# A change to a kernel

A Trainium2 kernel in raw Bass. Each change is traced through the code before it is run; then its result is given, and at the end why.

## The inputs

From the reference program:

~~~python
D_MODEL = 1024
BATCH = 1
SEQ = 256
DEPTH = 1
HEAD_DIM = 64
SWA_HEADS = 8
SWA_KV_HEADS = 2
SWA_WINDOW = 128
SWA_BLOCK = 128
MOBA_HEADS = 8
MOBA_BLOCK = 256
MOBA_TOPK = 3
MOBA_Q_CHUNK = 16
N_EXPERTS = 64
TOP_K = 8
N_GROUPS = 8
TOPK_GROUPS = 4
EXPERT_FF = 256
SHARED_FF = 256
ROUTED_SCALE = 2.5
DISPATCH_BLOCK = 128
DEEPNORM_ALPHA = (2.0 * DEPTH) ** 0.25
DEEPNORM_BETA = (8.0 * DEPTH) ** -0.25
LN_EPS = 1e-5
NEG_INF = -1e30
SWA_Q_W = SWA_HEADS * HEAD_DIM
SWA_KV_W = SWA_KV_HEADS * HEAD_DIM
MOBA_W = MOBA_HEADS * HEAD_DIM
IN_COLS = SWA_Q_W + 2 * SWA_KV_W + 3 * MOBA_W + 2 * D_MODEL
kernel_name = "hybrid_swa_moba_gated_moe_deepnorm"
F32 = jnp.float32
_drawn_inputs = setup_inputs
def setup_inputs(seed: int = 0) -> dict:
    key = jax.random.key(seed)
    ks = jax.random.split(key, 18)
    D, L, E, F = D_MODEL, DEPTH, N_EXPERTS, EXPERT_FF
    nrm = jax.random.normal
    col_scale = np.ones((IN_COLS,), np.float32)
    va0 = SWA_Q_W + SWA_KV_W
    col_scale[va0:va0 + SWA_KV_W] = DEEPNORM_BETA
    vb0 = SWA_Q_W + 2 * SWA_KV_W + 2 * MOBA_W
    col_scale[vb0:vb0 + MOBA_W] = DEEPNORM_BETA
    return {
        "x": nrm(ks[0], (BATCH, SEQ, D), F32),
        "w_in": nrm(ks[1], (L, D, IN_COLS), F32) * (D ** -0.5) * jnp.asarray(col_scale),
        "swa_sinks": nrm(ks[2], (L, SWA_HEADS), F32) * 0.5,
        "w_branch_swa": nrm(ks[3], (L, SWA_Q_W, D), F32) * (SWA_Q_W ** -0.5) * DEEPNORM_BETA,
        "w_branch_moba": nrm(ks[4], (L, MOBA_W, D), F32) * (MOBA_W ** -0.5) * DEEPNORM_BETA,
        "w_out": nrm(ks[5], (L, D, D), F32) * (D ** -0.5) * DEEPNORM_BETA,
        "ln1_g": 1.0 + 0.05 * nrm(ks[6], (L, D), F32),
        "ln1_b": 0.02 * nrm(ks[7], (L, D), F32),
        "w_router": nrm(ks[8], (L, D, E), F32) * (D ** -0.5),
        "router_bias": 0.01 * nrm(ks[9], (L, E), F32),
        "w_exp_gate": nrm(ks[10], (L, E, D, F), F32) * (D ** -0.5) * DEEPNORM_BETA,
        "w_exp_up": nrm(ks[11], (L, E, D, F), F32) * (D ** -0.5) * DEEPNORM_BETA,
        "w_exp_down": nrm(ks[12], (L, E, F, D), F32) * (F ** -0.5) * DEEPNORM_BETA,
        "w_sh_gate": nrm(ks[13], (L, D, SHARED_FF), F32) * (D ** -0.5) * DEEPNORM_BETA,
        "w_sh_up": nrm(ks[14], (L, D, SHARED_FF), F32) * (D ** -0.5) * DEEPNORM_BETA,
        "w_sh_down": nrm(ks[15], (L, SHARED_FF, D), F32) * (SHARED_FF ** -0.5) * DEEPNORM_BETA,
        "ln2_g": 1.0 + 0.05 * nrm(ks[16], (L, D), F32),
        "ln2_b": 0.02 * nrm(ks[17], (L, D), F32),
    }
def setup_inputs(seed=0):
    import zlib
    import numpy as np
    out = dict(_drawn_inputs(seed))
    spreads = {}
    factors = {'swa_sinks': 8.0, 'router_bias': 2.677, 'ln2_b': 2.881}
    for name, (base, spread) in spreads.items():
        noise = np.random.default_rng([zlib.crc32(name.encode()), seed]).standard_normal(out[name].shape)
        drawn = base * np.exp(spread * noise) if base else spread * noise
        out[name] = __import__('jax').numpy.asarray(drawn.astype(out[name].dtype))
    for name, factor in factors.items():
        out[name] = (out[name] * factor).astype(out[name].dtype)
    return out
~~~

## The kernel

This version passes the check below. Parts that the changes do not touch are left out, as marked.

~~~python
from contextlib import ExitStack
import concourse.bass as bass
from concourse import mybir
F32 = mybir.dt.float32
F32R = mybir.dt.float32r
BF16 = mybir.dt.bfloat16
I32 = mybir.dt.int32
ALU = mybir.AluOpType
ACT = mybir.ActivationFunctionType
AX_X = mybir.AxisListType.X
P = 128
SEQ = 256
TILES = SEQ // P
D = 1024
KC = D // P
HEAD_DIM = 64
SWA_HEADS = 8
MOBA_HEADS = 8
N_EXPERTS = 64
N_GROUPS = 8
PER_GROUP = N_EXPERTS // N_GROUPS
TOPK_GROUPS = 4
FF = 256
ROUTED_SCALE = 2.5
ALPHA = 2.0 ** 0.25
LN_EPS = 1e-5
NEG_INF = -1e30
BIG = 3e38
IN_COLS = 4352
CHUNK = 768
N_CHUNKS = -(-IN_COLS // CHUNK)
K_COL = 512
GATE_COL = 2304
RING = 6
SLOT = 3 * KC * FF
W_UP = KC * FF
W_DOWN = 2 * KC * FF
SLOTS = 64
PAIRS = N_EXPERTS // 2
ROUNDS = SEQ // SLOTS
UNROLL = RING // 2
LOADS_PEELED = UNROLL
EXTRA = 2
LN_DVE_COLS, LN_POOL_COLS = slice(0, 768), slice(768, D)
SWA_PAIRS = SWA_HEADS // 2
HEAD_PAIRS = (SWA_HEADS + MOBA_HEADS) // 2
SLOPES = [2.0 ** (-8.0 * (i + 1) / (SWA_HEADS + MOBA_HEADS)) for i in range(SWA_HEADS + MOBA_HEADS)]
ATT_SCALE = HEAD_DIM ** -0.5
QKV_UNITS = 16
GATE_UNITS = 2 * D // P
UNITS = QKV_UNITS + GATE_UNITS
def heads_of(pair):
    if pair < SWA_PAIRS:
        return [(pair, pair), (pair + SWA_PAIRS, pair + SWA_PAIRS)]
    c = pair - SWA_PAIRS
    return [(SWA_HEADS + 2 * c + i, 2 * c + i) for i in range(2)]
def evacuated(unit):
    if unit < QKV_UNITS:
        return ("act" if unit % 2 == 0 else "dve"), unit // 2 + 1
    return "act", QKV_UNITS // 2 + unit - QKV_UNITS + 1
def block_program(nc, x, w_in, swa_sinks, w_branch_swa, w_branch_moba, w_out, ln1_g, ln1_b, w_router, router_bias,
                  w_exp_gate, w_exp_up, w_exp_down, w_sh_gate, w_sh_up, w_sh_down, ln2_g, ln2_b, out):
    with ExitStack() as ctx:
        def sem(name):
            return ctx.enter_context(nc.semaphore(name))
        bank = [ctx.enter_context(nc.psum_tensor(f"bank{i}", [P, 512], F32)) for i in range(8)]
        ring_at, h_at = 0, RING * SLOT
        const_at = h_at + TILES * D
        gates_at = const_at + 896
        work_at = gates_at + GATE_UNITS * SEQ
        sbuf_base = -(-nc.sbuf_base // 32) * 32
        sbuf_end = nc.sbuf_usable_end
        def at(name, offset, shape, dt=F32):
            n = mybir.dt.size(dt)
            for s in shape:
                n *= s
            assert sbuf_base + 4 * offset + n <= sbuf_end, name
            return nc.alloc_sbuf_tensor_at(name, [P, *shape], dt, offset=sbuf_base + 4 * offset)
# ... lines 79 to 81 left out
        before = at("before", const_at + 128, [P], BF16)
# ... lines 83 to 86 left out
        gates = at("gates", gates_at, [GATE_UNITS, SEQ])
        tables = at("tables", gates_at, [GATE_UNITS * SEQ])
        q_swa = at("q_swa", work_at, [4, SEQ])
        q_moba = at("q_moba", work_at + 1024, [4, SEQ])
        k_swa = at("k_swa", work_at + 2048, [SEQ])[:, :]
        v_swa = at("v_swa", work_at + 2304, [TILES, P])[:, :, :]
        k_moba = at("k_moba", work_at + 2560, [4, SEQ])
        v_moba = at("v_moba", work_at + 3584, [TILES, 512])
        prob = at("prob", work_at + 4608, [2, 2, 384])
        hT = at("hT", work_at + 6144, [KC, SEQ])
        dist_swa = at("dist_swa", work_at + 8192, [384])
        dist_moba = at("dist_moba", work_at + 8576, [384])
        ln1_gb = at("ln1_gb", work_at + 2560, [2, D])
        sh_silu = at("sh_silu", work_at + 3072, [2, SEQ])
        sh_hidT = at("sh_hidT", work_at + 3584, [2, SEQ])
        h_part = [at(f"h_part{i}", work_at + 1024 * i, [TILES, D], BF16) for i in range(3)]
        y_top = at("y_top", work_at + 3072, [D], F32R)
        y_rest = at("y_rest", work_at + 4096, [D], F32R)
        choiceT = [at(f"choiceT{i}", work_at + 5120 + 256 * i, [SEQ], F32R) for i in range(3)]
        choose = [at(f"choose{i}", work_at + 5888 + 128 * i, [TILES, P], BF16) for i in range(3)]
        choose_w = [at(f"choose_w{i}", work_at + 6272 + 256 * i, [TILES, P]) for i in range(3)]
        xg = at("xg", work_at + 7040, [KC, P])
        silu_sb = at("silu_sb", work_at + 8064, [FF])
        hid = at("hid", work_at + 8320, [FF])
        hidT = at("hidT", work_at + 8576, [FF])
        choice_wT = at("choice_wT", work_at + 8832, [SEQ])
        def piece(base, at, shape):
            n = 1
            for s in shape:
                n *= s
            v = base[:, at:at + n]
            if len(shape) == 2:
                v = v.rearrange("p (a b) -> p a b", b=shape[1])
            if len(shape) == 3:
                v = v.rearrange("p (a b c) -> p a b c", b=shape[1], c=shape[2])
            return v
# ... lines 123 to 166 left out
        w_in_in = [sem(f"w_in_in{c}") for c in range(N_CHUNKS)]
        kv_swa_in = sem("kv_swa_in")
        branch_in = [sem("branch_swa_in"), sem("branch_moba_in")]
        w_out_in = [sem("w_out_in0"), sem("w_out_in1")]
        shared_in, sinks_in, router_in, bias_in = sem("shared_in"), sem("sinks_in"), sem("router_in"), sem("bias_in")
        ln1_in, ln2_in = sem("ln1_in"), sem("ln2_in")
        gate_up_in = [sem(f"gate_up_in{s}") for s in range(RING)]
        down_in = [sem(f"down_in{s}") for s in range(RING)]
        out_done = sem("out_done")
        pool_step, const_ready = sem("pool_step"), sem("const_ready")
        dve_step, act_step = sem("dve_step"), sem("act_step")
        x_turned, xT_act, xT_dve = sem("x_turned"), sem("xT_act"), sem("xT_dve")
        proj_done, proj_act, proj_dve = sem("proj_done"), sem("proj_act"), sem("proj_dve")
        scores_done, biased_done, max_done, exp_done = sem("scores_done"), sem("biased_done"), sem("max_done"), sem("exp_done")
        prob_ready, prob_turned, probT_ready = sem("prob_ready"), sem("prob_turned"), sem("probT_ready")
        pv_done, att_ready = sem("pv_done"), sem("att_ready")
        branch_done, mix_ready, w_out_done = sem("branch_done"), sem("mix_ready"), sem("w_out_done")
        ln_var_ready, ln_root_ready, ln_rstd_ready, ln_norm = sem("ln_var_ready"), sem("ln_root_ready"), sem("ln_rstd_ready"), sem("ln_norm")
        ln_dve, ln_pool = sem("ln_dve"), sem("ln_pool")
        h_turned, hT_act, hT_dve = sem("h_turned"), sem("hT_act"), sem("hT_dve")
        logits_done, logit_exp = sem("logits_done"), sem("logit_exp")
        chosen_ready, lines_done, over_ready = sem("chosen_ready"), sem("lines_done"), sem("over_ready")
# ... lines 189 to 196 left out
        R_LO, R_HI, R_GU, R_T = bank[0], bank[1], bank[2], bank[3]
        acc = [bank[4], bank[5], bank[6], bank[7]]
        w_out_bank = [bank[0], bank[1], bank[6], bank[7]]
        def static_zero(*counts):
            return all(isinstance(c, int) for c in counts) and sum(counts) == 0
        def slot_gate(s):
            return ring[:, s, 0:W_UP].rearrange("p (k f) -> p k f", k=KC)
        def slot_up(s):
            return ring[:, s, W_UP:W_DOWN].rearrange("p (k f) -> p k f", k=KC)
        def slot_gate_up(s):
            return ring[:, s, 0:W_DOWN].rearrange("p (g k f) -> p k g f", g=2, k=KC)
        def slot_down(s):
            return ring[:, s, W_DOWN:SLOT].rearrange("p (c n) -> p c n", c=FF // P)
        def chunk_view(c):
            w = min(CHUNK, IN_COLS - c * CHUNK)
            return ring[:, c, 0:KC * w].rearrange("p (k n) -> p k n", k=KC), w
        block = ctx.enter_context(nc.Block())
        PER_ROUND = [len(range(s, PAIRS, UNROLL)) for s in range(UNROLL)]
        def unit_outputs():
            res = []
            for u in range(QKV_UNITS):
                b = bank[u % 2]
                if u == 0:
                    res.append((k_swa, b[:, 0:SEQ]))
                elif u == 1:
                    res.append((v_swa, b[:, 0:SEQ].rearrange("p (t n) -> p t n", t=TILES)))
                elif u < 6:
                    res.append((q_swa[:, u - 2, :], b[:, 0:SEQ]))
                elif u < 10:
                    res.append((q_moba[:, u - 6, :], b[:, 0:SEQ]))
                elif u < 14:
                    res.append((k_moba[:, u - 10, :], b[:, 0:SEQ]))
                else:
                    res.append((v_moba[:, u - 14, :], b[:, :]))
            return res
        @block.sync
        def _(sp):
            def load_gate_up(e, slot):
                sp.dma_start(slot_gate(slot), w_exp_gate[0, e].rearrange("(k p) f -> p k f", p=P)).then_inc(gate_up_in[slot], 16)
                sp.dma_start(slot_up(slot), w_exp_up[0, e].rearrange("(k p) f -> p k f", p=P)).then_inc(gate_up_in[slot], 16)
            def load_down(e, slot):
                sp.dma_start(slot_down(slot), w_exp_down[0, e].rearrange("(c p) n -> p c n", p=P)).then_inc(down_in[slot], 16)
            def load_expert(e, slot):
                load_gate_up(e, slot)
                load_down(e, slot)
            def load_pair(q, j, rnd):
                sp.wait_ge(gate_up_done, rnd * PAIRS + q - (UNROLL - 1))
                for i in range(2):
                    load_gate_up(2 * q + i, 2 * j + i)
                sp.wait_ge(down_hi, rnd * PAIRS + q - (UNROLL - 1))
                for i in range(2):
                    load_down(2 * q + i, 2 * j + i)
            sp.dma_start(h_sb[:, 0, :], x[0, 0:P, :]).then_inc(x_in[0], 16)
            w_in_v = w_in[0].rearrange("(k p) n -> p k n", p=P)
            for c in range(N_CHUNKS):
# ... lines 252 to 255 left out
                else:
                    sp.dma_start(v, w_in_v[:, :, c * CHUNK:c * CHUNK + w]).then_inc(w_in_in[c], 16)
            sp.wait_ge(proj_done, 6)
            b0 = ring[:, 0, 0:4 * D].rearrange("p (c n) -> p c n", c=4)
            for i in range(2):
                sp.dma_start(b0[64 * i:64 * i + 64], w_branch_swa[0, 256 * i:256 * i + 256].rearrange("(c p) n -> p c n", p=64)).then_inc(branch_in[0], 16)
            sp.wait_ge(proj_done, 12)
            sp.dma_start(ring[:, 1, 0:4 * D].rearrange("p (c n) -> p c n", c=4),
                         w_branch_moba[0].rearrange("(c p) n -> p c n", p=P)).then_inc(branch_in[1], 16)
            w_out_v = w_out[0].rearrange("(k p) n -> p k n", p=P)
            sp.wait_ge(proj_done, QKV_UNITS)
            sp.dma_start(ring[:, 2, :].rearrange("p (k n) -> p k n", k=6), w_out_v[:, 0:6]).then_inc(w_out_in[0], 16)
            sp.wait_ge(proj_done, QKV_UNITS + 6)
            sp.dma_start(ring[:, 3, 0:2 * D].rearrange("p (k n) -> p k n", k=2), w_out_v[:, 6:8]).then_inc(w_out_in[1], 16)
            sp.wait_ge(proj_done, QKV_UNITS + 12)
            sp.dma_start(slot_gate(4), w_sh_gate[0].rearrange("(k p) f -> p k f", p=P)).then_inc(shared_in, 16)
            sp.dma_start(slot_up(4), w_sh_up[0].rearrange("(k p) f -> p k f", p=P)).then_inc(shared_in, 16)
            sp.dma_start(slot_down(4), w_sh_down[0].rearrange("(c p) n -> p c n", p=P)).then_inc(shared_in, 16)
            sp.wait_ge(att_ready, HEAD_PAIRS)
            sp.wait_ge(proj_done, UNITS)
            for i, v in enumerate((ln1_g, ln1_b)):
                sp.dma_start(ln1_gb[:, i, :], v[0:1, :].partition_broadcast(P)).then_inc(ln1_in, 16)
# ... lines 278 to 286 left out
            def load_rest(rnd):
                turns = (PAIRS - LOADS_PEELED) // UNROLL
                with sp.Fori(1, 1 + turns) as it:
                    for j in range(UNROLL):
                        load_pair(it * UNROLL + j, j, rnd)
                for q in range(LOADS_PEELED + turns * UNROLL, PAIRS):
                    load_pair(q, q % UNROLL, rnd)
# ... lines 294 to 313 left out
        def _(pool):
            n = 0
            def step(ins):
                nonlocal n
                n += 1
                ins.then_inc(pool_step, 1)
                pool.wait_ge(pool_step, n)
            step(pool.memset(ident[:, :], 0.0))
            pool.affine_select(out=ident[:, :], in_=ident[:, :], compare_op=ALU.not_equal, fill=1.0,
                               base=0, pattern=[[-1, P]], channel_multiplier=1).then_inc(const_ready, 1)
            for dist in (dist_swa, dist_moba):
                step(pool.iota(dist[:, 0:256], [[1, 256]], base=-P, channel_multiplier=-1, allow_small_or_imprecise_dtypes=True))
                step(pool.iota(dist[:, 256:384], [[1, P]], base=0, channel_multiplier=-1, allow_small_or_imprecise_dtypes=True))
                step(pool.affine_select(out=dist[:, 0:256], in_=dist[:, 0:256], compare_op=ALU.is_ge, fill=NEG_INF,
                                        base=P, pattern=[[-1, 256]], channel_multiplier=1))
                step(pool.affine_select(out=dist[:, 256:384], in_=dist[:, 256:384], compare_op=ALU.is_ge, fill=NEG_INF,
                                        base=0, pattern=[[-1, P]], channel_multiplier=1))
            step(pool.affine_select(out=dist_swa[:, 0:256], in_=dist_swa[:, 0:256], compare_op=ALU.is_gt, fill=NEG_INF,
                                    base=0, pattern=[[1, 256]], channel_multiplier=-1))
            step(pool.memset(ones[:, :], 1.0))
            step(pool.affine_select(out=before[:, :], in_=ones[:, :], compare_op=ALU.is_gt, fill=0.0,
                                    base=0, pattern=[[1, P]], channel_multiplier=-1))
            pool.iota(place_ids[:, :], [[1, SLOTS]], base=1, channel_multiplier=0,
                      allow_small_or_imprecise_dtypes=True).then_inc(const_ready, 1)
            for l, (gb, loaded) in enumerate(((ln1_gb, ln1_in), (ln2_gb, ln2_in))):
                pool.wait_ge(loaded, 32)
                for t in range(TILES):
                    v = h_sb[:, t, LN_POOL_COLS]
                    pool.wait_ge(ln_norm, l * TILES + t + 1)
                    step(pool.tensor_tensor(v, v, gb[:, 0, LN_POOL_COLS], ALU.mult))
                    pool.tensor_tensor(v, v, gb[:, 1, LN_POOL_COLS], ALU.add).then_inc(ln_pool, 1)
                if l == 0:
                    pool.wait_ge(part_ready, 1)
                    pool.tensor_tensor(h_rem, h_sb[:, :, :], h_part[0][:, :, :], ALU.subtract).then_inc(rem_ready, 1)
                    pool.wait_ge(rem_ready, 1)
                    pool.wait_ge(part_ready, 2)
                    pool.tensor_tensor(h_part[2][:, :, :], h_rem, h_part[1][:, :, :], ALU.subtract).then_inc(part_ready, 1)
        @block.scalar
        def _(act):
            act.dma_start(h_sb[:, 1, :], x[0, P:2 * P, :]).then_inc(x_in[1], 16)
            act.dma_start(sinks, swa_sinks[0:1, :].partition_broadcast(P)).then_inc(sinks_in, 16)
            act.dma_start(bias_r, router_bias[0:1, :].partition_broadcast(P)).then_inc(bias_in, 16)
            act.dma_start(wr_sb[:, :, :], w_router[0].rearrange("(k p) e -> p k e", p=P)).then_inc(router_in, 16)
            for t in range(TILES):
                act.wait_ge(x_turned, 2 * t + 1)
                act.activation(hT[:, 0:4, t * P:(t + 1) * P], bank[4 + 2 * t][:, :].rearrange("p (k n) -> p k n", k=4),
                               ACT.Copy).then_inc(xT_act, 1)
            units = unit_outputs()
            for u in range(0, QKV_UNITS, 2):
                act.wait_ge(proj_done, u + 1)
                act.activation(units[u][0], units[u][1], ACT.Copy).then_inc(proj_act, 1)
            act.wait_ge(sinks_in, 16)
            for pr in range(HEAD_PAIRS):
                for h in range(2):
                    i = 2 * pr + h
                    act.wait_ge(max_done, i + 1)
                    for part, cols in enumerate((slice(0, 256), slice(256, 384))):
                        p_ap = prob[:, pr % 2, h, cols]
                        last = act.activation(p_ap, p_ap, ACT.Exp, bias=neg_max[:, i, part:part + 1], scale=ATT_SCALE,
                                              accum_out=row_sum[:, i, part:part + 1])
                    if pr < SWA_PAIRS:
                        head = heads_of(pr)[h][1]
                        last = act.activation(sink_exp[:, i, :], neg_max[:, i, :], ACT.Exp, bias=sinks[:, head:head + 1])
                    last.then_inc(exp_done, 1)
                for g in (2 * pr, 2 * pr + 1):
                    act.wait_ge(proj_done, QKV_UNITS + g + 1)
                    act.activation(gates[:, g, :], bank[g % 2][:, 0:SEQ], ACT.Exp, scale=-1.0).then_inc(proj_act, 1)
                for h in range(2):
                    act.wait_ge(prob_turned, 2 * pr + h + 1)
                    if pr >= 2:
                        act.wait_ge(pv_done, pr - 1)
                    act.activation(probT[:, pr % 2, h, :], bank[5 + h][:, 0:384], ACT.Copy).then_inc(probT_ready, 1)
            def load_table(function):
                act.activation(unused, ident[:, 0:1], function)
            def root(l, t):
                act.wait_ge(ln_var_ready, l * TILES + t + 1)
                act.activation(ln_root[:, t, :], ln_var[:, t, :], ACT.Sqrt).then_inc(ln_root_ready, 1)
            def take_turned_h(t, g):
                act.wait_ge(h_turned, 2 * t + g + 1)
                act.activation(hT[:, 4 * g:4 * g + 4, t * P:(t + 1) * P],
                               bank[2 + 2 * t + g][:, :].rearrange("p (k n) -> p k n", k=4), ACT.Copy).then_inc(hT_act, 1)
            def centre(l, t):
                act.wait_ge(ln_rstd_ready, l * TILES + t + 1)
                v = h_sb[:, t, LN_POOL_COLS]
                act.activation(v, v, ACT.Identity, bias=ln_shift[:, t, :], scale=ln_rstd[:, t, :]).then_inc(ln_norm, 1)
# ... lines 399 to 410 left out
            act.wait_ge(ln_pool, TILES)
            act.activation(h_part[0][:, :, :], h_sb[:, :, :], ACT.Copy).then_inc(part_ready, 1)
            act.wait_ge(logits_done, 1)
            act.activation(r_exp, bank[0][:, 0:2 * P].rearrange("p (t e) -> p t e", t=TILES)[:, :, 0:N_EXPERTS],
                           ACT.Exp, scale=-1.0).then_inc(logit_exp, 1)
            act.wait_ge(rem_ready, 1)
            act.activation(h_part[1][:, :, :], h_rem, ACT.Copy).then_inc(part_ready, 1)
            for c in range(2):
                act.wait_ge(shared_gu, c + 1)
                act.activation(sh_silu[:, c, :], bank[4 + 2 * c][:, 0:SEQ], ACT.Silu).then_inc(shared_silu, 1)
            def take_lo(n, rnd):
                act.wait_ge(gather_lo, rnd * PAIRS + n + 1)
                act.activation(xg[:, 0:4, :], R_LO[:, :].rearrange("p (k n) -> p k n", k=4), ACT.Copy).then_inc(xg_lo, 1)
            def take_turned(p, j, rnd, what):
                act.wait_ge(turned, rnd * (PAIRS + 1) + p + 2)
                if "hidden" in what:
                    last = act.activation(hidT[:, :], R_T[:, 0:FF], ACT.Copy)
                if "choice" in what:
                    if not static_zero(p + 1, rnd):
                        act.wait_ge(choice_ready, rnd * PAIRS + p + 1)
                    last = act.activation(choice_wT[:, :], R_T[:, 256:512], ACT.Copy, accum_out=place_weight[(j + 1) % UNROLL])
                last.then_inc(turned_ready, 1)
            def pair(p, j, rnd, last):
# ... lines 434 to 443 left out
                for half, (b, done) in enumerate(((R_LO, down_lo), (R_HI, down_hi))):
                    act.wait_ge(done, rnd * PAIRS + p + 1)
                    act.activation(y_top[:, 512 * half:512 * half + 512], b[:, :], ACT.Copy).then_inc(y_top_ready, 1)
            def all_pairs(rnd):
                take_lo(0, rnd)
                take_turned(-1, UNROLL - 1, rnd, "choice")
                pair(0, 0, rnd, False)
                with act.Fori(0, (PAIRS - 2) // UNROLL) as it:
                    for i in range(UNROLL):
                        pair(it * UNROLL + (1 + i), (1 + i) % UNROLL, rnd, False)
                pair(PAIRS - 1, (PAIRS - 1) % UNROLL, rnd, True)
# ... lines 455 to 464 left out
        def _(dve):
            n = 0
            def step(ins):
                nonlocal n
                n += 1
                ins.then_inc(dve_step, 1)
                dve.wait_ge(dve_step, n)
            for t in range(TILES):
                dve.wait_ge(x_turned, 2 * t + 2)
                dve.tensor_copy(hT[:, 4:8, t * P:(t + 1) * P],
                                bank[5 + 2 * t][:, :].rearrange("p (k n) -> p k n", k=4)).then_inc(xT_dve, 1)
            units = unit_outputs()
            for u in range(1, QKV_UNITS, 2):
                dve.wait_ge(proj_done, u + 1)
                dve.tensor_copy(units[u][0], units[u][1]).then_inc(proj_dve, 1)
            dve.wait_ge(sinks_in, 16)
            step(dve.tensor_scalar(sinks8, sinks, 1.0 / ATT_SCALE, None, ALU.mult))
            dve.wait_ge(const_ready, 2)
            def take_att(pr):
                att = q_swa[:, pr, :] if pr < SWA_PAIRS else q_moba[:, pr - SWA_PAIRS, :]
                dve.wait_ge(pv_done, pr + 1)
                dve.tensor_copy(att, bank[4][:, 0:SEQ]).then_inc(att_ready, 1)
            parts = (slice(0, 256), slice(256, 384))
            for pr in range(HEAD_PAIRS):
                dist = dist_swa if pr < SWA_PAIRS else dist_moba
                for h, (slope, head) in enumerate(heads_of(pr)):
                    i = 2 * pr + h
                    p_ap = prob[:, pr % 2, h, :]
# ... lines 493 to 504 left out
                    else:
                        dve.tensor_scalar(neg_max[:, i, :], row_max[:, i, :], -ATT_SCALE, None, ALU.mult).then_inc(max_done, 1)
                if pr >= 1:
                    take_att(pr - 1)
# ... lines 509 to 518 left out
                if pr == HEAD_PAIRS - 1:
                    take_att(pr)
                dve.wait_ge(proj_act, QKV_UNITS // 2 + 2 * pr + 2)
                g = gates[:, 2 * pr:2 * pr + 2, :]
                step(dve.tensor_scalar(g, g, 1.0, None, ALU.add))
# ... lines 524 to 531 left out
            def layer_norm(l, gb, loaded, banks, banks_done):
                for t in range(TILES):
# ... lines 534 to 542 left out
                    step(dve.bn_aggr(ln_mv[:, t, :], ln_stats[:, t, :]))
                    dve.tensor_scalar(ln_var[:, t, :], ln_mv[:, t, 1:2], LN_EPS, None, ALU.add).then_inc(ln_var_ready, 1)
                    if t == 0:
                        dve.wait_ge(loaded, 32)
# ... lines 547 to 560 left out
            dve.wait_ge(h_turned, 2 * TILES)
            dve.tensor_copy(hT[:, 4:8, P:SEQ], bank[5][:, :].rearrange("p (k n) -> p k n", k=4)).then_inc(hT_dve, 1)
            dve.wait_ge(logit_exp, 1)
            step(dve.tensor_scalar(r_one, r_exp, 1.0, None, ALU.add))
# ... lines 565 to 595 left out
            step(last)
            dve.tensor_scalar(chosen, expert_marked, BIG, None, ALU.is_equal).then_inc(chosen_ready, 1)
            dve.wait_ge(chosen_ready, 1)
            step(dve.tensor_tensor(masked, score, chosen, ALU.mult))
# ... lines 600 to 616 left out
            def choose_for(q, j):
                shape = [P, TILES, 2, SLOTS]
                dve.tensor_tensor(choose[j][:, :, :].rearrange("p t (e s) -> p t e s", e=2),
                                  place[:, :, bass.ds(2 * q, 2)].unsqueeze(3).to_broadcast(shape),
                                  place_ids[:, :].unsqueeze(1).unsqueeze(1).to_broadcast(shape), ALU.is_equal).then_inc(choose_ready, 1)
            def weigh(q, j, rnd):
                shape = [P, TILES, 2, SLOTS]
                dve.wait_ge(choose_ready, rnd * (PAIRS + 1) + q + 1)
                dve.tensor_tensor(choose_w[j][:, :, :].rearrange("p t (e s) -> p t e s", e=2),
                                  weight[:, :, bass.ds(2 * q, 2)].unsqueeze(3).to_broadcast(shape),
                                  choose[j][:, :, :].rearrange("p t (e s) -> p t e s", e=2), ALU.mult).then_inc(choose_w_ready, 1)
            def take_hi(q, rnd):
                dve.wait_ge(gather_hi, rnd * PAIRS + q + 1)
                dve.tensor_copy(xg[:, 4:8, :], R_HI[:, :].rearrange("p (k n) -> p k n", k=4)).then_inc(xg_hi, 1)
            def form_choiceT(q, j, rnd):
                dve.wait_ge(turned_ready, rnd * (PAIRS + 1) + q + 1)
                dve.tensor_scalar(choiceT[j][:, :], choice_wT[:, :], 0.0, None, ALU.is_gt).then_inc(choice_ready, 1)
            def pair(p, j, rnd, last):
                if not last:
# ... lines 636 to 645 left out
                for half, b in enumerate((R_LO, R_HI)):
                    cols = slice(512 * half, 512 * half + 512)
                    dve.wait_ge(y_top_ready, 2 * (rnd * PAIRS + p) + half + 1)
                    dve.tensor_tensor(y_rest[:, cols], b[:, :], y_top[:, cols].bitcast(F32), ALU.subtract).then_inc(y_ready, 1)
            def all_pairs(rnd):
                for q in range(2):
                    choose_for(q, q)
                    weigh(q, q, rnd)
                take_hi(0, rnd)
                form_choiceT(0, 0, rnd)
                pair(0, 0, rnd, False)
                with dve.Fori(0, (PAIRS - 2) // UNROLL) as it:
                    for i in range(UNROLL):
                        pair(it * UNROLL + (1 + i), (1 + i) % UNROLL, rnd, False)
                pair(PAIRS - 1, (PAIRS - 1) % UNROLL, rnd, True)
# ... lines 661 to 663 left out
            with dve.If(more == 1):
                with dve.Fori(1, ROUNDS) as rnd:
                    dve.wait_ge(turned, rnd * (PAIRS + 1))
                    dve.tensor_scalar(place_ids[:, :], place_ids[:, :], float(SLOTS), None, ALU.add).then_inc(round_ready, 1)
                    dve.wait_ge(round_ready, rnd)
                    all_pairs(rnd)
            layer_norm(1, ln2_gb, ln2_in, acc, moe_done)
        @block.tensor
        def _(pe):
            def turn(banks, done):
                for t in range(TILES):
                    for g in range(2):
                        for kk in range(4):
                            k = 4 * g + kk
                            last = pe.transpose(banks[2 * t + g][:, kk * P:(kk + 1) * P], h_sb[:, t, k * P:(k + 1) * P], ident[:, :])
                        last.then_inc(done, 1)
            pe.wait_ge(const_ready, 1)
            for t in range(TILES):
                pe.wait_ge(x_in[t], 16)
            turn([bank[4], bank[5], bank[6], bank[7]], x_turned)
            pe.wait_ge(xT_act, 2)
            pe.wait_ge(xT_dve, 2)
            def project(u):
                b = bank[u % 2]
                if u >= 2:
                    who, count = evacuated(u - 2)
                    pe.wait_ge(proj_act if who == "act" else proj_dve, count)
                if u == 1:
                    w, _ = chunk_view(0)
                    for t in range(TILES):
                        for k in range(KC):
                            last = pe.matmul(b[:, t * P:(t + 1) * P], hT[:, k, t * P:(t + 1) * P], w[:, k, 640:768],
                                             start=(k == 0), stop=(k == KC - 1))
                elif u in (14, 15):
                    w, _ = chunk_view(2)
                    t = u - 14
                    for k in range(KC):
                        last = pe.matmul(b[:, :], hT[:, k, t * P:(t + 1) * P], w[:, k, 256:768],
                                         start=(k == 0), stop=(k == KC - 1))
                else:
                    if u < 6:
                        col = K_COL if u == 0 else 0
                    elif u < 14:
                        col = 768 + 128 * (u - 6)
                    else:
                        col = GATE_COL + P * (u - QKV_UNITS)
                    c, off = col // CHUNK, col % CHUNK
                    pe.wait_ge(kv_swa_in if u == 0 else w_in_in[c], 16)
                    w, _ = chunk_view(c)
                    for k in range(KC):
                        if 2 <= u < 6:
                            for g in range(2):
                                col = HEAD_DIM * (SWA_PAIRS * g + u - 2)
                                last = pe.matmul(b[64 * g:64 * g + 64, 0:SEQ], w[:, k, col:col + HEAD_DIM], hT[:, k, :],
                                                 start=(k == 0), stop=(k == KC - 1))
                        else:
                            last = pe.matmul(b[:, 0:SEQ], w[:, k, off:off + P], hT[:, k, :],
                                             start=(k == 0), stop=(k == KC - 1))
                last.then_inc(proj_done, 1)
            for u in range(QKV_UNITS):
                project(u)
            def score(pr):
                q = q_swa[:, pr, :] if pr < SWA_PAIRS else q_moba[:, pr - SWA_PAIRS, :]
                k = k_swa if pr < SWA_PAIRS else k_moba[:, pr - SWA_PAIRS, :]
                for h in range(2):
                    rows = slice(64 * h, 64 * h + 64)
                    if pr >= 1:
                        pe.wait_ge(biased_done, 2 * (pr - 1) + h + 1)
                    pe.matmul(bank[2 + h][:, 0:256], q[rows, P:SEQ], k[rows, 0:SEQ], start=True, stop=True)
                    pe.matmul(bank[2 + h][:, 256:384], q[rows, 0:P], k[rows, 0:P], start=True, stop=True).then_inc(scores_done, 1)
            def turn_prob(pr):
                for h in range(2):
                    pe.wait_ge(prob_ready, 2 * pr + h + 1)
                    if pr >= 1:
                        pe.wait_ge(probT_ready, 2 * (pr - 1) + h + 1)
                    for to, fr in ((0, 256), (128, 0), (256, 128)):
                        last = pe.transpose(bank[5 + h][:, to:to + P], prob[:, pr % 2, h, fr:fr + P], ident[:, :])
                    last.then_inc(prob_turned, 1)
            def times_v(pr):
# ... lines 743 to 753 left out
                last.then_inc(pv_done, 1)
            pe.wait_ge(proj_act, QKV_UNITS // 2)
            pe.wait_ge(proj_dve, QKV_UNITS // 2)
            for pr in range(HEAD_PAIRS):
                score(pr)
# ... lines 759 to 768 left out
            def project_out(k, t):
                pe.wait_ge(mix_ready, k + 1)
                for half in range(2):
                    last = pe.matmul(w_out_bank[2 * t + half][:, :], gates[:, k, t * P:(t + 1) * P],
                                     w_o[k][:, 512 * half:512 * half + 512], start=(k == 0), stop=(k == KC - 1))
                if k == KC - 1:
                    last.then_inc(w_out_done, 1)
            pe.wait_ge(branch_in[0], 32)
            pe.wait_ge(branch_in[1], 16)
            pe.wait_ge(att_ready, HEAD_PAIRS - 1)
            pe.wait_ge(biased_done, 2 * HEAD_PAIRS)
            for j in range(KC):
                if j >= 2:
                    pe.wait_ge(mix_ready, j - 1)
                for b, (w, att) in enumerate(((w_swa, q_swa), (w_moba, q_moba))):
                    for c in range(4):
                        if j == 0 and b == 1 and c == 3:
                            pe.wait_ge(att_ready, HEAD_PAIRS)
                        last = pe.matmul(bank[2 + 2 * (j % 2) + b][:, 0:SEQ], w[:, c, j * P:(j + 1) * P], att[:, c, :],
                                         start=(c == 0), stop=(c == 3))
                last.then_inc(branch_done, 1)
                if j == 1:
                    pe.wait_ge(w_out_in[0], 16)
                    pe.wait_ge(w_out_in[1], 16)
                    pe.wait_ge(proj_act, QKV_UNITS // 2 + GATE_UNITS)
                if 1 <= j < KC - 1:
                    for t in range(TILES):
# ... lines 796 to 831 left out
            def shared_down():
                pe.wait_ge(shared_hid, 2)
                for t in range(TILES):
                    for half in range(2):
                        for c in range(2):
                            last = pe.matmul(acc[2 * t + half][:, :], sh_hidT[:, c, t * P:(t + 1) * P],
                                             slot_down(4)[:, c, 512 * half:512 * half + 512],
                                             start=(c == 0), stop=(c == 1))
                last.then_inc(shared_done, 1)
            def gather(q, j, rnd):
                pe.wait_ge(choose_ready, rnd * (PAIRS + 1) + q + 1)
                for g, (b, done) in enumerate(((R_LO, gather_lo), (R_HI, gather_hi))):
                    for kk in range(4):
                        k = 4 * g + kk
                        for t in range(TILES):
                            for i, part in enumerate(h_part):
                                last = pe.matmul(b[:, kk * P:(kk + 1) * P], part[:, t, k * P:(k + 1) * P], choose[j][:, t, :],
                                                 start=(t == 0 and i == 0), stop=(t == TILES - 1 and i == 2))
                    last.then_inc(done, 1)
            def turn_choice(q, j, rnd):
                pe.wait_ge(choose_w_ready, rnd * (PAIRS + 1) + q + 1)
                for t in range(TILES):
                    last = pe.transpose(R_T[:, 256 + t * P:256 + (t + 1) * P], choose_w[j][:, t, :], ident[:, :])
                return last
            def scatter(j, done=None):
                for t in range(TILES):
                    for half in range(2):
                        for y in (y_top, y_rest):
                            last = pe.matmul(acc[2 * t + half][:, :], choiceT[j][:, t * P:(t + 1) * P],
                                             y[:, 512 * half:512 * half + 512], start=False, stop=False, skip_group_check=True)
                    if done is not None:
                        last.then_inc(done, 1)
            def pair(p, turn_no, j, rnd, first, last_pair):
                fill = rnd * PER_ROUND[j] + turn_no + 1
# ... lines 866 to 894 left out
                for half, (b, done) in enumerate(((R_LO, down_lo), (R_HI, down_hi))):
                    for c in range(FF // P):
                        for i in range(2):
                            last = pe.matmul(b[64 * i:64 * i + 64, :], hidT[:, c * P + 64 * i:c * P + 64 * i + 64],
                                             slot_down(2 * j + i)[:, c, 512 * half:512 * half + 512],
                                             start=(c == 0), stop=(c == FF // P - 1))
                    last.then_inc(done, 1)
            def all_pairs(rnd):
                gather(0, 0, rnd)
# ... lines 904 to 926 left out
_INS = ["x", "w_in", "swa_sinks", "w_branch_swa", "w_branch_moba", "w_out", "ln1_g", "ln1_b", "w_router", "router_bias",
        "w_exp_gate", "w_exp_up", "w_exp_down", "w_sh_gate", "w_sh_up", "w_sh_down", "ln2_g", "ln2_b"]
def kernel(**inputs):
# ... lines 930 to 934 left out
    for name in _INS:
        a = np.ascontiguousarray(inputs[name])
        arrays[f"in_{name}_dram"] = a
        args.append(nc.dram_tensor(f"in_{name}_dram", a.shape, mybir.dt.from_np(a.dtype), kind="ExternalInput").ap())
    out = nc.dram_tensor("out_0_dram", (1, SEQ, D), F32, kind="ExternalOutput").ap()
# ... lines 940 to 943 left out
~~~

## The check

Each version is built for the chip and then run in the instruction-level simulator with its race detector on. The run must end, and the outputs must be finite and agree with the reference within bounds. A version can fail by a data race, a semaphore race, a deadlock, NaN or inf, wrong values, a read of memory that it has not written, or a refusal by the build. The simulator fills memory that was never written with NaN and refuses most reads of bytes that still belong to an earlier tile. The race detector takes semaphore waits and drains, with what follows from them, as order. Queue order serves between TensorE's matmuls and transposes, except in the row-tile case below; on another engine it does not order a compute instruction's write after an earlier compute instruction's read, whatever the distance. It also counts as data races, when nothing orders them, two engines on one PSUM bank and 32-partition quadrant, reads included; two matmuls from different row tiles of one tiling mode into one bank and quadrant; and two Pool instructions in which different Q7 cores both read or both write the same 16 partitions, the cores being counted from each operand's start partition. A wait on an engine's compute instruction covers its earlier compute instructions. Most reads of SBUF or PSUM bytes last written under another tensor's name are refused, padding included.

## Change 1, to the kernel above

~~~diff
--- before.py
+++ after.py
@@ -49,6 +49,7 @@
 QKV_UNITS = 16
 GATE_UNITS = 2 * D // P
 UNITS = QKV_UNITS + GATE_UNITS
+FIRST_OF_CHUNK = (1, 2, 6, 12, 16, 22, 28)
 def heads_of(pair):
     if pair < SWA_PAIRS:
         return [(pair, pair), (pair + SWA_PAIRS, pair + SWA_PAIRS)]
@@ -96,6 +97,16 @@
         hT = at("hT", work_at + 6144, [KC, SEQ])
         dist_swa = at("dist_swa", work_at + 8192, [384])
         dist_moba = at("dist_moba", work_at + 8576, [384])
+        xT = at("xT", work_at + 2560, [KC, SEQ])
+        xT_lo = at("xT_lo", work_at + 6144, [KC, SEQ], F32R)
+        xT_hi = at("xT_hi", gates_at, [KC, SEQ], F32R)
+        xT_hi_kept = at("xT_hi_kept", ring_at + SLOT + 4 * D, [KC, SEQ], F32R)
+        chunk_lo = [at(f"chunk_lo{c}", ring_at + c * SLOT, [SLOT], F32R) for c in range(N_CHUNKS)]
+        w_hi = [at(f"w_hi{i}", gates_at + KC * SEQ + i * D, [KC, P], F32R) for i in range(2)]
+        w_hi += [at("w_hi2", ring_at + (RING - 1) * SLOT + W_DOWN, [KC, P], F32R)]
+        w_hi_gate = [at(f"w_hi_gate{i}", ring_at + 4 * D + i * D, [KC, P], F32R) for i in range(2)]
+        w_hi_v = [at("w_hi_v0", ring_at + 4 * D, [KC, SEQ], F32R), at("w_hi_v1", gates_at + KC * SEQ, [KC, SEQ], F32R)]
+        q_lo = [at("q_lo0", work_at + 1024, [KC, P], F32R), at("q_lo1", work_at + 4608, [KC, P], F32R)]
         ln1_gb = at("ln1_gb", work_at + 2560, [2, D])
         sh_silu = at("sh_silu", work_at + 3072, [2, SEQ])
         sh_hidT = at("sh_hidT", work_at + 3584, [2, SEQ])
@@ -176,6 +187,8 @@
         pool_step, const_ready = sem("pool_step"), sem("const_ready")
         dve_step, act_step = sem("dve_step"), sem("act_step")
         x_turned, xT_act, xT_dve = sem("x_turned"), sem("xT_act"), sem("xT_dve")
+        xT_hi_ready, xT_lo_ready, xT_kept = sem("xT_hi_ready"), sem("xT_lo_ready"), sem("xT_kept")
+        w_hi_ready, w_lo_ready, w_lo_gate = sem("w_hi_ready"), sem("w_lo_ready"), sem("w_lo_gate")
         proj_done, proj_act, proj_dve = sem("proj_done"), sem("proj_act"), sem("proj_dve")
         scores_done, biased_done, max_done, exp_done = sem("scores_done"), sem("biased_done"), sem("max_done"), sem("exp_done")
         prob_ready, prob_turned, probT_ready = sem("prob_ready"), sem("prob_turned"), sem("probT_ready")
@@ -217,9 +230,9 @@
             for u in range(QKV_UNITS):
                 b = bank[u % 2]
                 if u == 0:
+                    res.append((v_swa, b[:, 0:SEQ].rearrange("p (t n) -> p t n", t=TILES)))
+                elif u == 1:
                     res.append((k_swa, b[:, 0:SEQ]))
-                elif u == 1:
-                    res.append((v_swa, b[:, 0:SEQ].rearrange("p (t n) -> p t n", t=TILES)))
                 elif u < 6:
                     res.append((q_swa[:, u - 2, :], b[:, 0:SEQ]))
                 elif u < 10:
@@ -227,8 +240,49 @@
                 elif u < 14:
                     res.append((k_moba[:, u - 10, :], b[:, 0:SEQ]))
                 else:
-                    res.append((v_moba[:, u - 14, :], b[:, :]))
+                    half = slice(256 * (u - 14), 256 * (u - 13))
+                    res.append((v_moba[:, :, half], b[:, :].rearrange("p (t n) -> p t n", t=TILES)))
             return res
+        def unit_weights(u):
+            if 2 <= u < 6:
+                w, _ = chunk_view(0)
+                w = w[:, :, 0:K_COL].rearrange("p k (g h d) -> p k g h d", g=2, h=SWA_PAIRS)[:, :, :, u - 2, :]
+                return 0, w, w_hi[u % 3], q_lo[u % 2]
+            if u == 1:
+                col, width = K_COL, P
+            elif u < 14:
+                col, width = 768 + P * (u - 6), P
+            elif u < QKV_UNITS:
+                col, width = 1792 + 256 * (u - 14), 256
+            else:
+                col, width = GATE_COL + P * (u - QKV_UNITS), P
+            c, off = col // CHUNK, col % CHUNK
+            full = min(CHUNK, IN_COLS - c * CHUNK)
+            lo = chunk_lo[c][:, 0:KC * full].rearrange("p (k n) -> p k n", k=KC)[:, :, off:off + width]
+            hi = w_hi[u % 3] if u < 14 else w_hi_v[u - 14] if u < QKV_UNITS else w_hi_gate[u % 2]
+            return c, chunk_view(c)[0][:, :, off:off + width], hi, lo
+        def split_hi(act, u):
+            c, w, hi, _ = unit_weights(u)
+            if u in FIRST_OF_CHUNK:
+                act.wait_ge(kv_swa_in if u == 1 else w_in_in[c], 16)
+            done = 0 if u < 4 else u - 2 if u < 14 else 6 if u == 14 else 14 if u == 15 else 15 if u < 18 else u - 1
+            if done:
+                act.wait_ge(proj_done, done)
+            if 2 <= u < 6:
+                hi = hi[:, :, :].rearrange("p k (g d) -> p k g d", g=2)
+            else:
+                hi = hi[:, :, :]
+            act.activation(hi, w, ACT.Copy).then_inc(w_hi_ready, 1)
+        def split_lo(eng, u):
+            _, w, hi, lo = unit_weights(u)
+            eng.wait_ge(w_hi_ready, u)
+            hi, lo = hi[:, :, :], lo[:, :, :]
+            if 2 <= u < 6:
+                hi = hi.rearrange("p k (g d) -> p k g d", g=2)
+                lo = lo.rearrange("p k (g d) -> p k g d", g=2)
+            if u in (4, 5):
+                eng.wait_ge(proj_done, u - 1)
+            eng.tensor_tensor(lo, w, hi.bitcast(F32), ALU.subtract).then_inc(w_lo_ready if u < QKV_UNITS else w_lo_gate, 1)
         @block.sync
         def _(sp):
             def load_gate_up(e, slot):
@@ -335,6 +389,11 @@
                                     base=0, pattern=[[1, P]], channel_multiplier=-1))
             pool.iota(place_ids[:, :], [[1, SLOTS]], base=1, channel_multiplier=0,
                       allow_small_or_imprecise_dtypes=True).then_inc(const_ready, 1)
+            pool.wait_ge(proj_done, 12)
+            pool.wait_ge(xT_hi_ready, 4)
+            pool.tensor_copy(xT_hi_kept[:, :, :], xT_hi[:, :, :].bitcast(F32)).then_inc(xT_kept, 1)
+            for u in range(QKV_UNITS, UNITS):
+                split_lo(pool, u)
             for l, (gb, loaded) in enumerate(((ln1_gb, ln1_in), (ln2_gb, ln2_in))):
                 pool.wait_ge(loaded, 32)
                 for t in range(TILES):
@@ -356,12 +415,23 @@
             act.dma_start(wr_sb[:, :, :], w_router[0].rearrange("(k p) e -> p k e", p=P)).then_inc(router_in, 16)
             for t in range(TILES):
                 act.wait_ge(x_turned, 2 * t + 1)
-                act.activation(hT[:, 0:4, t * P:(t + 1) * P], bank[4 + 2 * t][:, :].rearrange("p (k n) -> p k n", k=4),
+                act.activation(xT[:, 0:4, t * P:(t + 1) * P], bank[4 + 2 * t][:, :].rearrange("p (k n) -> p k n", k=4),
                                ACT.Copy).then_inc(xT_act, 1)
+            for t in range(TILES):
+                for g in range(2):
+                    if g == 1:
+                        act.wait_ge(xT_dve, t + 1)
+                    act.activation(xT_hi[:, 4 * g:4 * g + 4, t * P:(t + 1) * P],
+                                   bank[4 + 2 * t + g][:, :].rearrange("p (k n) -> p k n", k=4), ACT.Copy).then_inc(xT_hi_ready, 1)
             units = unit_outputs()
-            for u in range(0, QKV_UNITS, 2):
-                act.wait_ge(proj_done, u + 1)
-                act.activation(units[u][0], units[u][1], ACT.Copy).then_inc(proj_act, 1)
+            for u in range(1, 4):
+                split_hi(act, u)
+            for u in range(QKV_UNITS):
+                if u % 2 == 0:
+                    act.wait_ge(proj_done, u + 1)
+                    act.activation(units[u][0], units[u][1], ACT.Copy).then_inc(proj_act, 1)
+                for n in {11: (14,), 12: (), 13: (15,), 14: (16, 17), 15: ()}.get(u, (u + 3,) if u else ()):
+                    split_hi(act, n)
             act.wait_ge(sinks_in, 16)
             for pr in range(HEAD_PAIRS):
                 for h in range(2):
@@ -378,11 +448,15 @@
                 for g in (2 * pr, 2 * pr + 1):
                     act.wait_ge(proj_done, QKV_UNITS + g + 1)
                     act.activation(gates[:, g, :], bank[g % 2][:, 0:SEQ], ACT.Exp, scale=-1.0).then_inc(proj_act, 1)
+                    if g % 2 == 0 and g + 2 < GATE_UNITS:
+                        split_hi(act, QKV_UNITS + g + 2)
                 for h in range(2):
                     act.wait_ge(prob_turned, 2 * pr + h + 1)
                     if pr >= 2:
                         act.wait_ge(pv_done, pr - 1)
                     act.activation(probT[:, pr % 2, h, :], bank[5 + h][:, 0:384], ACT.Copy).then_inc(probT_ready, 1)
+                if pr < HEAD_PAIRS - 1:
+                    split_hi(act, QKV_UNITS + 2 * pr + 3)
             def load_table(function):
                 act.activation(unused, ident[:, 0:1], function)
             def root(l, t):
@@ -471,12 +545,26 @@
                 dve.wait_ge(dve_step, n)
             for t in range(TILES):
                 dve.wait_ge(x_turned, 2 * t + 2)
-                dve.tensor_copy(hT[:, 4:8, t * P:(t + 1) * P],
+                dve.tensor_copy(xT[:, 4:8, t * P:(t + 1) * P],
                                 bank[5 + 2 * t][:, :].rearrange("p (k n) -> p k n", k=4)).then_inc(xT_dve, 1)
             units = unit_outputs()
-            for u in range(1, QKV_UNITS, 2):
-                dve.wait_ge(proj_done, u + 1)
-                dve.tensor_copy(units[u][0], units[u][1]).then_inc(proj_dve, 1)
+            for t in range(TILES):
+                for g in range(2):
+                    dve.wait_ge(xT_hi_ready, 2 * t + g + 1)
+                    if g == 0:
+                        dve.wait_ge(xT_act, t + 1)
+                    v = (slice(None), slice(4 * g, 4 * g + 4), slice(t * P, (t + 1) * P))
+                    if g == 1:
+                        dve.wait_ge(xT_dve, t + 1)
+                    dve.tensor_tensor(xT_lo[v], xT[v], xT_hi[v].bitcast(F32), ALU.subtract).then_inc(xT_lo_ready, 1)
+            for u in range(1, 4):
+                split_lo(dve, u)
+            for u in range(1, QKV_UNITS):
+                if u % 2 == 1:
+                    dve.wait_ge(proj_done, u + 1)
+                    dve.tensor_copy(units[u][0], units[u][1]).then_inc(proj_dve, 1)
+                if u + 3 < QKV_UNITS:
+                    split_lo(dve, u + 3)
             dve.wait_ge(sinks_in, 16)
             step(dve.tensor_scalar(sinks8, sinks, 1.0 / ATT_SCALE, None, ALU.mult))
             dve.wait_ge(const_ready, 2)
@@ -688,37 +776,38 @@
                 if u >= 2:
                     who, count = evacuated(u - 2)
                     pe.wait_ge(proj_act if who == "act" else proj_dve, count)
-                if u == 1:
+                if u == 0:
+                    pe.wait_ge(kv_swa_in, 16)
                     w, _ = chunk_view(0)
                     for t in range(TILES):
                         for k in range(KC):
-                            last = pe.matmul(b[:, t * P:(t + 1) * P], hT[:, k, t * P:(t + 1) * P], w[:, k, 640:768],
+                            last = pe.matmul(b[:, t * P:(t + 1) * P], xT[:, k, t * P:(t + 1) * P], w[:, k, 640:768],
                                              start=(k == 0), stop=(k == KC - 1))
-                elif u in (14, 15):
-                    w, _ = chunk_view(2)
-                    t = u - 14
-                    for k in range(KC):
-                        last = pe.matmul(b[:, :], hT[:, k, t * P:(t + 1) * P], w[:, k, 256:768],
-                                         start=(k == 0), stop=(k == KC - 1))
                 else:
-                    if u < 6:
-                        col = K_COL if u == 0 else 0
-                    elif u < 14:
-                        col = 768 + 128 * (u - 6)
+                    _, _, hi, lo = unit_weights(u)
+                    if u == 1:
+                        pe.wait_ge(xT_hi_ready, 4)
+                        pe.wait_ge(xT_lo_ready, 4)
+                    if u < QKV_UNITS:
+                        pe.wait_ge(w_lo_ready, u)
+                        x_hi = xT_hi
                     else:
-                        col = GATE_COL + P * (u - QKV_UNITS)
-                    c, off = col // CHUNK, col % CHUNK
-                    pe.wait_ge(kv_swa_in if u == 0 else w_in_in[c], 16)
-                    w, _ = chunk_view(c)
-                    for k in range(KC):
-                        if 2 <= u < 6:
-                            for g in range(2):
-                                col = HEAD_DIM * (SWA_PAIRS * g + u - 2)
-                                last = pe.matmul(b[64 * g:64 * g + 64, 0:SEQ], w[:, k, col:col + HEAD_DIM], hT[:, k, :],
-                                                 start=(k == 0), stop=(k == KC - 1))
-                        else:
-                            last = pe.matmul(b[:, 0:SEQ], w[:, k, off:off + P], hT[:, k, :],
-                                             start=(k == 0), stop=(k == KC - 1))
+                        pe.wait_ge(w_lo_gate, u - QKV_UNITS + 1)
+                        x_hi = xT_hi_kept
+                    if u == QKV_UNITS:
+                        pe.wait_ge(xT_kept, 1)
+                    if u in (14, 15):
+                        for t in range(TILES):
+                            toks = slice(t * P, (t + 1) * P)
+                            for k in range(KC):
+                                for i, (a, w) in enumerate(((x_hi, hi), (x_hi, lo), (xT_lo, hi))):
+                                    last = pe.matmul(b[:, 256 * t:256 * t + 256], a[:, k, toks], w[:, k, :],
+                                                     start=(k == 0 and i == 0), stop=(k == KC - 1 and i == 2))
+                    else:
+                        for k in range(KC):
+                            for i, (w, a) in enumerate(((hi, x_hi), (lo, x_hi), (hi, xT_lo))):
+                                last = pe.matmul(b[:, 0:SEQ], w[:, k, :], a[:, k, :],
+                                                 start=(k == 0 and i == 0), stop=(k == KC - 1 and i == 2))
                 last.then_inc(proj_done, 1)
             for u in range(QKV_UNITS):
                 project(u)
~~~

### Trace

1. Hunks in order.
- `FIRST_OF_CHUNK` is added.
- New SBUF names: `xT` (work 2560..4608), `xT_lo` (6144..8192), `xT_hi` (gates 0..2048), `xT_hi_kept` (slot 1, 4096..6144), `chunk_lo*` over the ring slots, `w_hi0/1` (gates 2048..4096), `w_hi2` (slot 5, 4096..5120), `w_hi_gate0/1` and `w_hi_v0` (slot 0, 4096..6144), `w_hi_v1` (gates 2048..4096), `q_lo0` (work 1024..2048), `q_lo1` (4608..5632).
- Six semaphores are added.
- Units 0 and 1 swap (V first), and units 14/15 become column halves.
- Helpers `unit_weights`, `split_hi` and `split_lo` are added.
- Pool gains the kept copy and `split_lo` for 16..31. Act gains hi splits, DVE lo splits, and PE three F32R products.

2. Chunk starts. Units 6..13 start at 768+128(u-6): unit 6 is chunk 1 and unit 12 is 1536, chunk 2. Units 14/15 start at 1792 and 2048, still chunk 2. Gates start at 2304+128g: 16 is chunk 3, 22 is 3072 (chunk 4), 28 is 3840 (chunk 5). This equals `FIRST_OF_CHUNK`, so Act waits for each load before the first read. The lines defining which columns `kv_swa_in` covers are left out. The old units 0 and 1 read 512:768 behind that wait alone, so it covers K and V.

3. x split. Act writes `xT[:, 0:4]`, DVE `xT[:, 4:8]`. Act then rereads bank 4+2t+g. Could it meet DVE on bank 5 or 7? `act.wait_ge(xT_dve, t + 1)` precedes g=1, and in the x split DVE does not read banks 4 or 6. DVE's subtraction waits on `xT_hi_ready` 2t+g+1, and on `xT_act` for g=0 or `xT_dve` for g=1, so all three operands are ordered. PE's later writes to banks 4..7 follow `pe.wait_ge(xT_hi_ready, 4)`.

4. Is `xT` overwritten too soon by `k_moba` or `v_moba`? The first such write is unit 10's evacuation, behind `proj_done` 11. PE passed unit 1 only after `xT_lo_ready` 4, and unit 0 was the last PE reader. That orders it.

5. `w_hi` rotation. Units 1, 2, 3 take indices 1, 2, 0 with no earlier user. Unit 4 takes index 1 after `proj_done` 2 (unit 1 finished); unit 13 takes index 1 after 11 (unit 10). `w_hi_v0` for 14 needs chunk 0 dead: done=6 covers units 0..5. `w_hi_v1` covers both `w_hi0` (last user 12) and `w_hi1` (13): done=14 covers both. `w_hi_gate` for 16 and 17 lies over `w_hi_v0`, used by 14: done=15 fits. Unit 18 replaces 16 after 17; unit 31 replaces 29 after 30. `proj_done` also covers the lo engine's read of hi, since PE waited on `w_lo_ready` or `w_lo_gate`.

6. `w_hi_ready` as an ordinal. Act issues 1,2,3; then u=1..10 issue 4..13, u=11 issues 14, u=13 issues 15, u=14 issues 16 and 17. The pair loop issues 18,19 at pr=0, 24,25 at pr=3, 30,31 at pr=6, none at pr=7. Order is ascending, so count u means unit u is ready. One engine increments each new semaphore (DVE `w_lo_ready`, Pool `w_lo_gate`), leaving no mixture of increments.

7. Can the projection phase block? First trip: PE unit 0 needs xT only; unit 1 needs `w_lo_ready` 1. DVE at u=1 evacuates after `proj_done` 2, then splits 4, whose hi needs `proj_done` 2. At u=2 it splits 5, needing `proj_done` 4; PE unit 3 needs DVE's evacuation 1 and lo 3, both earlier.
Last trips: DVE at u=12 stalls on `w_hi_ready` 15; Act issues that after `proj_done` 14; PE unit 13 needs lo 13 (DVE u=10) and DVE evacuation 6 (u=11), both already issued. DVE then evacuates 13, and PE runs 15. No cycle here.

8. Attention phase: PE 19 needs hi 19, which Act issues after taking `prob_turned` 1 and 2. That is safe if PE turns pair 0 before projecting 19. The order of calls in lines 759-768 is left out. Printed DVE and Act code takes pair pr's probabilities inside trip pr, which suits `turn_prob(pr)` in that trip but does not prove it. This stays open as a risk.

9. Does a gate evacuation destroy `xT_hi`? `gates[:, 0]` is written after `proj_done` 17, and PE waited on `xT_kept` at unit 16. The kept copy lands in slot 1 past 4096 after `proj_done` 12; chunk 1 is units 6..11, finished by then. The branch DMA writes slot 1 only to 4D=4096, so the two are disjoint.

10. Ring reloads. Slot 0 to 4096 after 6; slot 2 after 16 (chunk 2 ends with unit 15); slot 3 after 22; slot 4 after 28: each matches its last unit. Expert loads are left out, but the printed `sp.wait_ge(proj_done, UNITS)` stands earlier on the same SP queue, so `w_hi_gate` and `xT_hi_kept` are dead by then. The hidden loads before it are the chunk loads.

11. Bytes under other names. The in-place lo replaces exactly the columns its own instruction reads; Act and DVE have read them as ring first, and PE reads them as `chunk_lo`. Neighbouring columns keep the ring name. Units 2..5 use `q_lo` instead. `q_lo0` is replaced for unit 4 after `proj_done` 3, `q_lo1` for unit 5 after 4. `q_moba` is written from unit 6 on, `prob` later still, and both are written before use. V's 640:768 stays untouched while K's 512:640 is split.

12. Does Act overwrite the hi that Pool is reading? Act's unit 18 waits for `proj_done` 17, behind `w_lo_gate` 1. Pool's instructions all start at partition 0, so each Q7 core keeps its own partitions.

13. Operands. Heads: (g h d) with h=u-2 gives column 256g+64(u-2)+d, the old 64*(4g+u-2), and the 128 hi columns give output partitions 64g+d. `w_hi2` starts where chunk 5 ends (8*512=4096). Units 14/15 write columns 256t of one bank; the second group's start clears bits, not data, as the Trainium skill's PSUM page says, and the first group is finished. The evacuation places [t, n] into `v_moba[:, :, half]`, correctly. F32R from an Act copy plus a subtraction through `bitcast(F32)` is the form of `y_top` and `y_rest`. Pool writing F32R touches only SBUF; the Trainium skill does not say more on it.

14. Values: hi·hi + lo·hi + hi·lo omits only lo·lo, a term near rounding size, so the gates and scores should stay close. K and V swap together in weights, outputs and banks: `evacuated(0)` is Act, `evacuated(1)` DVE, as the loops do.

15. Weighing: no printed fault. The riskiest new access is the gates write over `xT_hi`, closed by `pe.wait_ge(xT_kept, 1)`. The leftover doubt is the hidden PE order against unit 19's hi split. The forecast is a pass.

Verdict before the run: it passes the check (chance of passing: 81 in 100).

### Result

The version passed the check.

## Why change 1 passed

A near version failed with a data race:

~~~text
PsumBankConflict: PSUM bank conflict (core 0): Activation READ(bank5) and the earlier DVE READ(bank5) both use PSUM bank 5, partitions 0-31, and nothing orders them: the earlier instruction is DVE instruction #1 and engine Activation is only synchronized with DVE instructions through #0.
Prior Instruction I-1015 : DVE TensorCopy wait:S[x_turned]>=2 out=[dt.float32@xT_69_set+1024:[[2048, 128], [256, 4], [1, 128]]] in=[dt.float32@bank5_set:[[512, 128], [1, 512]]]  update:S[xT_dve]++1
[cut]
~~~

From that version to this one:

~~~diff
--- before.py
+++ after.py
@@ -420,5 +420,6 @@
             for t in range(TILES):
                 for g in range(2):
-                    act.wait_ge(x_turned, 2 * t + g + 1)
+                    if g == 1:
+                        act.wait_ge(xT_dve, t + 1)
                     act.activation(xT_hi[:, 4 * g:4 * g + 4, t * P:(t + 1) * P],
                                    bank[4 + 2 * t + g][:, :].rearrange("p (k n) -> p k n", k=4), ACT.Copy).then_inc(xT_hi_ready, 1)
~~~

The easiest place to break is the second read of the turned x. DVE's `tensor_copy` reads bank 5 (t=0) or bank 7 (t=1) into `xT`, and Act then reads the same bank again into `xT_hi` for g=1. The check counts two engines on one PSUM bank and quadrant as a race, reads included; the Trainium skill's PSUM page says the same of the chip, where such reads collide and mostly return wrong data.

The line that keeps it right is `act.wait_ge(xT_dve, t + 1)` under `if g == 1:`. The DVE copy increments `xT_dve` on completion, so Act reads bank 5 after count 1 and bank 7 after count 2.

The near version had `act.wait_ge(x_turned, 2 * t + g + 1)` there. That orders Act after PE's transposes only. Its message names the Activation read of bank 5 against the DVE TensorCopy that writes `xT` and increments `xT_dve`, and says Activation is synchronized with DVE only through #0.

For g=0 no DVE instruction of the x split reads bank 4 or 6, and Act's own earlier `x_turned` waits cover PE's writes. In the weight path, `w_hi_ready`, `w_lo_ready`, `w_lo_gate` and `proj_done` order each split and each buffer reuse.

The trace in hindsight. The forecast was right. Step 3 decided it: it asked about Act meeting DVE on bank 5 or 7 and closed the question with `act.wait_ge(xT_dve, t + 1)`, the line the near version lacked. Recounted against the code, no step's conclusion is false, but two details are. Step 7 says that PE unit 0 needs xT only, while it also waits for `kv_swa_in`. Step 11 names Act and DVE as the readers of the in-place columns, while for the gate units Pool does the subtraction.

Step 8 left open the PE order in left-out lines against unit 19's hi split; the pass settles that no deadlock arises there in the simulator. Steps 2 and 10 rested partly on left-out loads, and step 13 on a likeness to `y_top` and `y_rest` for the F32R split, with nothing printed for Pool writing F32R; the build accepted it. The final step ranked `xT_kept` as the riskiest access; that is a real hazard and is closed, but the near version failed at the bank reads. Chip behaviour of this version: not run.

To carry over. When a change makes a second engine reread a PSUM bank that another engine already evacuates, check for a wait on that engine's completion, not only on the producer's, since two reads of one bank and quadrant also conflict.
